# A change to a kernel

A Trainium2 kernel in raw Bass. Each change is traced through the code before it is run; then its result is given, and at the end why.

## The inputs

From the reference program:

~~~python
D_MODEL = 1024
BATCH = 1
SEQ = 256
DEPTH = 1
CHUNK = 64
Q_BLOCK = 128
POOL_WINDOWS = (2, 4, 8, 16)
N_POOL_GROUPS = len(POOL_WINDOWS)
POOL_WIDTH = D_MODEL // 2
POOL_GROUP = POOL_WIDTH // N_POOL_GROUPS
N_HEADS = 4
HEAD_DIM = D_MODEL // 16
V_HEAD_DIM = 2 * HEAD_DIM
QK_WIDTH = N_HEADS * 2 * HEAD_DIM
ATTN_WIDTH = N_HEADS * V_HEAD_DIM
ROT_DIM = HEAD_DIM // 4
ROPE_THETA = 500000.0
N_BRANCHES = 2
IN_WIDTH = POOL_WIDTH + 2 * QK_WIDTH + ATTN_WIDTH + N_BRANCHES * D_MODEL
N_EXPERTS = 32
TOP_K = 4
D_EXPERT = D_MODEL
SWIGLU_LIMIT = 7.0
SWIGLU_ALPHA = 1.702
NORM_EPS = 1e-6
kernel_name = "hybrid_pool_diffattn_moe_block"
_drawn_inputs = setup_inputs
def setup_inputs(seed: int = 0) -> dict:
    key = jax.random.key(seed)
    ks = jax.random.split(key, 26)
    f32 = jnp.float32
    nrm = lambda k, shape, sc: jax.random.normal(k, shape, f32) * sc
    L, D, E, F = DEPTH, D_MODEL, N_EXPERTS, D_EXPERT
    return {
        "x": nrm(ks[0], (BATCH, SEQ, D), 1.0),
        "mix_norm_g": 1.0 + nrm(ks[1], (L, D), 0.05),
        "w_in": nrm(ks[2], (L, D, IN_WIDTH), D ** -0.5),
        "b_branch_gate": nrm(ks[3], (L, N_BRANCHES * D), 0.02),
        "pool_w": nrm(ks[4], (L, N_POOL_GROUPS, POOL_GROUP, POOL_GROUP), POOL_GROUP ** -0.5),
        "pool_scale": 1.0 + nrm(ks[5], (L, POOL_WIDTH), 0.1),
        "pool_up": nrm(ks[6], (L, POOL_WIDTH, D), POOL_WIDTH ** -0.5),
        "q_norm_g": 1.0 + nrm(ks[7], (L, HEAD_DIM), 0.05),
        "k_norm_g": 1.0 + nrm(ks[8], (L, HEAD_DIM), 0.05),
        "lambda_q1": nrm(ks[9], (L, HEAD_DIM), 0.1),
        "lambda_k1": nrm(ks[10], (L, HEAD_DIM), 0.1),
        "lambda_q2": nrm(ks[11], (L, HEAD_DIM), 0.1),
        "lambda_k2": nrm(ks[12], (L, HEAD_DIM), 0.1),
        "subln_g": 1.0 + nrm(ks[13], (L, V_HEAD_DIM), 0.05),
        "attn_up": nrm(ks[14], (L, ATTN_WIDTH, D), ATTN_WIDTH ** -0.5),
        "w_out": nrm(ks[15], (L, D, D), D ** -0.5),
        "ffn_norm_g": 1.0 + nrm(ks[16], (L, D), 0.05),
        "router_w": nrm(ks[17], (L, D, E), D ** -0.5),
        "router_b": nrm(ks[18], (L, E), 0.01),
        "exp_w_gate": nrm(ks[19], (L, E, D, F), D ** -0.5),
        "exp_b_gate": nrm(ks[20], (L, E, F), 0.02),
        "exp_w_up": nrm(ks[21], (L, E, D, F), D ** -0.5),
        "exp_b_up": nrm(ks[22], (L, E, F), 0.02),
        "exp_w_down": nrm(ks[23], (L, E, F, D), F ** -0.5),
        "exp_b_down": nrm(ks[24], (L, E, D), 0.02),
    }
def setup_inputs(seed=0):
    import zlib
    import numpy as np
    out = dict(_drawn_inputs(seed))
    spreads = {}
    factors = {'b_branch_gate': 3.16,
     'lambda_k1': 5.419,
     'exp_b_gate': 7.054,
     'exp_b_up': 8.0,
     'exp_b_down': 6.691}
    for name, (base, spread) in spreads.items():
        noise = np.random.default_rng([zlib.crc32(name.encode()), seed]).standard_normal(out[name].shape)
        drawn = base * np.exp(spread * noise) if base else spread * noise
        out[name] = __import__('jax').numpy.asarray(drawn.astype(out[name].dtype))
    for name, factor in factors.items():
        out[name] = (out[name] * factor).astype(out[name].dtype)
    return out
~~~

## The kernel

This version passes the check below. Parts that the changes do not touch are left out, as marked.

~~~python
from contextlib import ExitStack
import numpy as np
import concourse.bass as bass
from concourse import mybir
ALU = mybir.AluOpType
ACT = mybir.ActivationFunctionType
AX = mybir.AxisListType
F32 = mybir.dt.float32
F32R = mybir.dt.float32r
BF16 = mybir.dt.bfloat16
I32 = mybir.dt.int32
U32 = mybir.dt.uint32
P = 128
D = 1024
S = 256
NT = S // P
NC = D // P
HEADS, HD, VD = 4, 64, 128
QK = HEADS * 2 * HD
POOLW = 512
NG = 4
PAD = 16
CHUNK = 64
ROT = HD // 4
# ... lines 25 to 27 left out
EPS = 1e-6
LIMIT, ALPHA = 7.0, 1.702
LAM_INIT = 0.8 - 0.6
MASKED = -1e30
HALF = 512
SLOTS = 8
PIECE = NC * HALF
BLOCK = 64
ROUNDS = S // BLOCK
UNROLL = 4
STEPS = E // UNROLL
# ... lines 39 to 45 stand in the diff
    c[:, C_TRI:C_TRI + P] = np.triu(np.ones((P, P)))
    c[:, C_ONES:C_ONES + P] = 1.0
    c[:, C_IOTA:C_IOTA + BLOCK] = np.arange(BLOCK)
    c[:, C_MINUS] = -((np.arange(P) // E) % 2)
    for g in range(NG):
        c[:, C_INV + 16 * g:C_INV + 16 * (g + 1)] = 1.0 / np.minimum(np.arange(1, 17), 2 << g)
    inv = (np.float32(500000.0) ** (-np.arange(0, ROT, 2, dtype=np.float32) / np.float32(ROT))).astype(np.float32)
    ang = np.arange(S, dtype=np.float32)[:, None] * inv[None, :]
    for t in range(NT):
# ... lines 55 to 57 left out
def build(nc, A, consts, out):
    with ExitStack() as ctx:
        def sb(name, shape, dt=F32):
            return ctx.enter_context(nc.sbuf_tensor(name, shape, dt))
        def sem(name):
            return ctx.enter_context(nc.semaphore(name))
        ps = ctx.enter_context(nc.psum_tensor("ps", [P, 8, HALF], F32))
        with ExitStack() as same_place:
            ring_r = [same_place.enter_context(nc.sbuf_tensor(f"ring_r{k}", [P, PIECE], F32R)) for k in range(SLOTS)]
        ring = sb("ring", [P, SLOTS, PIECE])
        xt = sb("xt", [P, NT, D])
        qk_tok = xt[:].rearrange("p t (w c) -> p w t c", w=2)
        con = sb("con", [P, C_WIDTH])
        cols = sb("cols", [P, R_ROWS])
        gain = sb("gain", [P, 2, 4])
        small = sb("small", [P, 256])
        with nc.sbuf_tensor("arena_r", [P, ARENA], F32R) as arena_r:
            pass
        arena = sb("arena", [P, ARENA])
# ... lines 77 to 82 stand in the diff
            at = taken[0]
            taken[0] += n
            assert taken[0] <= ARENA, taken[0]
            return arena[:, at:at + n]
        places = {}
        hT = part(NC * S).rearrange("p (c s) -> p c s", c=NC)
        places["q"] = taken[0]
        qT = part(HEADS * S).rearrange("p (h s) -> p h s", h=HEADS)
        places["k"] = taken[0]
        kT = part(HEADS * S).rearrange("p (h s) -> p h s", h=HEADS)
        places["gate"] = taken[0]
        gate = part(2 * NC * S).rearrange("p (c s) -> p c s", c=2 * NC)
        vtok = part(NT * 512).rearrange("p (t c) -> p t c", t=NT)
        places["u"] = taken[0]
        uT = part(NG * (S + PAD)).rearrange("p (g s) -> p g s", g=NG)
        places["p"] = taken[0]
        pT = part(NG * S).rearrange("p (g s) -> p g s", g=NG)
        sums = part(2 * (S + PAD)).rearrange("p (b s) -> p b s", b=2)
        prob = part(2 * 2 * S).rearrange("p (b m s) -> p b m s", b=2, m=2)
        diff = part(2 * S).rearrange("p (b s) -> p b s", b=2)
        diffT = part(2 * S).rearrange("p (b s) -> p b s", b=2)
        otok_flat = part(NT * 512)
        otok = otok_flat.rearrange("p (t c) -> p t c", t=NT)
        def pair(hi, lo, chunks):
            return tuple(arena_r[:, a:a + chunks * S].rearrange("p (c s) -> p c s", c=chunks) for a in (hi, lo))
        o_split = pair(places["q"], places["k"], HEADS)
        y_split = pair(places["u"], places["p"], NG)
        m_split = pair(places["gate"], places["gate"] + NC * S, NC)
# ... lines 111 to 116 stand in the diff
        gk = part(HD)
        poolw = part(NG * P).rearrange("p (g d) -> p g d", g=NG)
        rw = part(NC * E).rearrange("p (c e) -> p c e", c=NC)
        rb = part(E)
        h2 = hT.rearrange("p c s -> p (c s)").rearrange("p (t d) -> p t d", t=NT)
        taken[0] = NC * S
        x2T = part(NC * S).rearrange("p (c s) -> p c s", c=NC)
        h_in = part(2 * NC * BLOCK).rearrange("p (b c h s) -> p b c h s", b=2, c=4, h=2)
# ... lines 125 to 132 left out
        pickT = part(S)
# ... lines 134 to 167 left out
        ss = small[:, 0:2]
        rstd = small[:, 2:4]
        qss = small[:, 8:40].rearrange("p (i g) -> p i g", i=4)
        qrs = small[:, 40:72].rearrange("p (i g) -> p i g", i=4)
        lam2 = small[:, 136:138]
        neglam = small[:, 138:139]
        mx = small[:, 140:144].rearrange("p (b m) -> p b m", b=2)
        den = small[:, 200:216].rearrange("p (u m) -> p u m", m=2)
        rden = small[:, 216:224]
# ... lines 177 to 182 stand in the diff
        subln8 = small[:, 184:185]
        psum4 = small[:, 188:190]
        ss2 = small[:, 196:200].rearrange("p (t h) -> p t h", t=NT)
        cnt = small[0:1, 192:193]
        cnt2 = small[0:1, 194:196]
        ropeb = sb("ropeb", [P, 8, 16])
        params = ([(gq, A["q_norm_g"][0:1, :].broadcast_to([P, HD])), (gk, A["k_norm_g"][0:1, :].broadcast_to([P, HD]))]
                  + [(lamv[:, i, :], A[n][0:1, :].broadcast_to([P, HD]))
                     for i, n in enumerate(("lambda_q1", "lambda_q2", "lambda_k1", "lambda_k2"))]
                  + [(poolw, A["pool_w"][0].rearrange("g c d -> c g d")),
                     (rw, A["router_w"][0].rearrange("(c p) e -> p c e", p=P)),
                     (rb, A["router_b"][0:1, :].broadcast_to([P, E]))])
        rows = [(R_MIXG, A["mix_norm_g"].rearrange("l (c p) -> (l c) p", p=P)),
                (R_BGATE, A["b_branch_gate"].rearrange("l (c p) -> (l c) p", p=P)),
                (R_PSCALE, A["pool_scale"].rearrange("l (c p) -> (l c) p", p=P)),
                (R_SUBLN, A["subln_g"]),
                (R_FFNG, A["ffn_norm_g"].rearrange("l (c p) -> (l c) p", p=P))]
        PARAMS = len(params)
        slot_in = [sem(f"slot_in{i}") for i in range(SLOTS)]
        piece_done = sem("piece_done")
        zero_col = sem("zero_col")
        x_in = [sem(f"x_in{t}") for t in range(NT)]
# ... lines 205 to 210 stand in the diff
        dve_step = sem("dve_step")
        pool_step = sem("pool_step")
        cols_T = sem("cols_T")
        cols_ready = sem("cols_ready")
# ... lines 215 to 221 stand in the diff
        h_lo = sem("h_lo")
        w_hi = sem("w_hi")
        w_lo = sem("w_lo")
        y_hi = sem("y_hi")
        strip_done = sem("strip_done")
        strip_free = [sem("strip_free0"), sem("strip_free1")]
        qk_var = sem("qk_var")
        qk_std = sem("qk_std")
# ... lines 230 to 293 left out
        w_in = A["w_in"][0].rearrange("(c p) n -> p c n", p=P)
        w_out = A["w_out"][0].rearrange("(c p) n -> p c n", p=P)
# ... lines 296 to 299 left out
        front = ([w_in[:, :, 512 + 512 * i:1024 + 512 * i] for i in range(3)] + [w_in[:, :, 0:512]]
                 + [w_in[:, :, 2048 + 512 * i:2560 + 512 * i] for i in range(2)]
                 + [whole(A["pool_up"][0])]
                 + [w_in[:, :, 3072 + 512 * i:3584 + 512 * i] for i in range(2)]
                 + [whole(A["attn_up"][0])] + [cut(w_out, 0), cut(w_out, 1)])
        Q_P, K_P, V_P, U_P, GA_P, PUP_P, GB_P, AUP_P, WO_P = 0, 1, 2, 3, 4, 6, 7, 9, 10
        FRONT = len(front)
# ... lines 307 to 309 left out
        LAND, HIS, H_SLOT = 4, 3, 7
        SPLIT = [K_P, V_P, U_P, GA_P, GA_P + 1, PUP_P, GB_P, GB_P + 1, AUP_P, WO_P, WO_P + 1]
        def hi_slot(n):
            return LAND + SPLIT.index(n) % HIS
        GB1, WO1 = GB_P + 1, WO_P + 1
        ORDER = [GB1 % LAND, H_SLOT, AUP_P % LAND, hi_slot(AUP_P), WO_P % LAND, hi_slot(WO_P), WO1 % LAND, hi_slot(WO1)]
        LEFT_BY = [GB1, GB1, AUP_P, AUP_P, WO_P, WO_P, WO1, WO1]
        assert sorted(ORDER) == list(range(SLOTS))
        BEFORE = [len([n for n in range(FRONT) if n % LAND == k]) for k in ORDER]
        def as_chunks(ap, wide):
            return ap.rearrange("p (c n) -> p c n", c=4 if wide else NC)
        def front_slot(n, wide=False):
            return as_chunks(ring[:, n % LAND, :], wide)
        def split_piece(n):
            return ring_r[hi_slot(n)][:], ring_r[n % LAND][:]
        def split_slot(n, wide=False):
            return tuple(as_chunks(ap, wide) for ap in split_piece(n))
        def slot(n):
            return as_chunks(ring[:, ORDER[n % SLOTS], :], True)
        h_split = tuple(ring_r[H_SLOT][:, NC * S * i:NC * S * (i + 1)].rearrange("p (c s) -> p c s", c=NC)
# ... lines 330 to 337 left out
        strips = ([("qkv", i) for i in range(6)] + [("u", g) for g in range(NG)]
                  + [("gate", c) for c in range(NC - 1)] + [("group", i) for i in range(2)] + [("gate", NC - 1)]
                  + [("pup", c) for c in range(NC)] + [("gate", NC + c) for c in range(NC)]
# ... lines 341 to 349 left out
            eng.wait_ge(strip_free[strip_no[s] % 2], strip_no[s] // 2 + 1)
        def front_piece_free(eng, n):
            last = {Q_P: ("qkv", 1), K_P: ("qkv", 3), V_P: ("qkv", 5), U_P: ("u", 3), GA_P: ("gate", 3),
                    GA_P + 1: ("gate", 7), PUP_P: ("pup", NC - 1), GB_P: ("gate", 11), GB_P + 1: ("gate", 15),
                    AUP_P: ("aup", NC - 1)}
            if n in last:
                strip_wait(eng, last[n])
            else:
# ... lines 358 to 369 stand in the diff
                    front_piece_free(sp, n - LAND)
                sp.dma_start(front_slot(n, wide=src.shape[1] == 4), src).then_inc(slot_in[n % LAND], 16)
                if n == PUP_P + LAND:
                    for k, name in enumerate(("exp_b_gate", "exp_b_up", "exp_b_down")):
                        for row in range(4):
                            half = row // 2
                            sp.dma_start(bias_raw[E * row:E * (row + 1), k, :],
                                         A[name][0][:, HALF * half:HALF * (half + 1)]).then_inc(bias_in, 16)
                if n == GB_P + 1:
                    sp.wait_ge(qk_T, 4)
                    for t in range(NT):
                        sp.dma_start(xt[:, t, :], A["x"][0, P * t:P * (t + 1), :]).then_inc(x_again, 16)
            def expert_pieces(step, at, first=False):
                for j in range(UNROLL):
                    for m, name in enumerate(("exp_w_gate", "exp_w_up", "exp_w_down")):
                        w = A[name][0].rearrange("e (h p c) n -> p e h (c n)", h=2, p=P)
                        for half in range(2):
                            n = PIECES_PER_EXPERT * j + 2 * m + half
                            if first and n < SLOTS:
                                front_piece_free(sp, LEFT_BY[n])
                            else:
                                sp.wait_ge(piece_done, at * (UNROLL * PIECES_PER_EXPERT) + (n - SLOTS + 1))
                            src = w[:, bass.ds(step * UNROLL + j, 1), half:half + 1, :]
                            src = src.rearrange("p e h n -> p (e h n)")
                            sp.dma_start(ring[:, ORDER[n % SLOTS], :], src).then_inc(slot_in[ORDER[n % SLOTS]], 16)
            expert_pieces(0, 0, first=True)
            with sp.Fori(1, STEPS) as step:
                expert_pieces(step, step)
            sp.wait_ge(rounds_ready, 1)
            rounds = sp.value_load(rounds_i[0:1, 0:1], min_val=1, max_val=ROUNDS)
            with sp.If(rounds > 1):
                with sp.Fori(1, rounds) as r:
                    with sp.Fori(0, STEPS) as step:
                        expert_pieces(step, r * STEPS + step)
            for t in range(NT):
                for half in range(2):
                    part_cols = slice(HALF * half, HALF * (half + 1))
                    sp.wait_ge(out_ready, 2 * t + half + 1)
                    sp.dma_start(out[0, P * t:P * (t + 1), part_cols], xt[:, t, part_cols]).then_inc(out_done, 16)
            sp.wait_ge(out_done, 16 * 2 * NT)
        @block.tensor
        def _(pe):
            mm, tr = nc.tensor.matmul, nc.tensor.transpose
            ALL = slice(None)
            def piece_wait(n):
                pe.wait_ge(slot_in[n % LAND], 16 * (n // LAND + 1))
# ... lines 416 to 418 left out
            def mm3(dst, a, b, start, stop):
                mm(dst, a[0], b[1], start=start, stop=False)
                mm(dst, a[1], b[0], start=False, stop=False)
                return mm(dst, a[0], b[0], start=False, stop=stop)
            def both(ops, *at):
                return tuple(ap[at] for ap in ops)
            def strip_start(s):
                n = strip_no[s]
# ... lines 427 to 455 stand in the diff
                        if t == 0 and c % 2 == 0:
                            split_wait(piece, c // 2)
                        last = mm3(strip_bank(s), both(h_split, ALL, c, tokens), both(split_slot(piece), ALL, c),
                                   start=(c == 0), stop=(c == NC - 1))
                    last.then_inc(strip_done, 1)
            for w in range(2):
                pe.wait_ge(qk_ready, NT * (w + 1))
                for t in range(NT):
                    for h in range(HEADS):
                        last = tr(ps[:, 4 + 2 * w + t, P * h:P * (h + 1)], qk_tok[:, w, t, P * h:P * (h + 1)], ident)
                    last.then_inc(qk_T, 1)
            def by_channel(s, piece, cc):
                strip_start(s)
                columns = slice(P * cc, P * (cc + 1))
                dst = strip_bank(s)[:, 0:S]
                for c in range(NC):
                    if cc == 0 and c % 2 == 0:
                        split_wait(piece, c // 2)
                    last = mm3(dst, both(split_slot(piece), ALL, c, columns), both(h_split, ALL, c),
# ... lines 475 to 478 left out
            def gate_strip(c):
                by_channel(("gate", c), (GA_P if c < NC else GB_P) + (c % NC) // 4, c % 4)
            def group_maps():
                pe.wait_ge(par_in, 16 * PARAMS)
                pe.wait_ge(pooled, NG)
                for i in range(2):
                    s = ("group", i)
                    strip_start(s)
                    for g in range(2):
                        last = mm(strip_bank(s)[:, S * g:S * (g + 1)], poolw[:, 2 * i + g, :], pT[:, 2 * i + g, :],
# ... lines 489 to 493 left out
            for step in range(STEPS_ATT):
                if step < len(units):
# ... lines 496 to 503 left out
                    for m in range(2):
                        b = 4 + 2 * (step % 2) + m
                        rows = slice(HD * m, HD * (m + 1))
                        mm(ps[:, b, 0:keys], qT[rows, h, P * t:P * (t + 1)], kT[rows, h, 0:keys],
                           start=True, stop=True)
                    for m in range(2):
                        b = 4 + 2 * (step % 2) + m
                        last = mm(ps[:, b, keys - CHUNK:keys], mask_q[:], mask_k[:],
# ... lines 512 to 516 left out
                if 1 <= step <= len(units):
# ... lines 518 to 521 left out
                    for kc in range(t + 1):
                        last = tr(ps[:, 2, P * kc:P * (kc + 1)], diff[:, (step - 1) % 2, P * kc:P * (kc + 1)], ident)
                    last.then_inc(diff_T, 1)
                if step >= 2:
# ... lines 526 to 532 left out
                    for kc in range(t + 1):
                        last = mm(ps[:, 3, VD * h:VD * (h + 1)], diffT[:, step % 2, P * kc:P * (kc + 1)],
                                  vtok[:, kc, VD * h:VD * (h + 1)], start=(kc == 0), stop=(kc == t))
                    last.then_inc(o_done, 1)
            def up(kind, piece, src):
                for m in range(NC):
                    strip_start((kind, m))
                    for k in range(4):
                        if m == 0:
                            split_wait(piece, k)
# ... lines 543 to 600 left out
            for b in range(4):
                mm(ps[:, b, :], zrow[:, 0:P], zrow[:], start=True, stop=True)
            pe.wait_ge(chosen_ready, 1)
            mm(ps[:, 5, 0:E], tri, chosen[:, 0, :], start=True, stop=True)
            mm(ps[:, 5, E:2 * E], ones, chosen[:, 0, :], start=True, stop=False)
            mm(ps[:, 5, E:2 * E], tri, chosen[:, 1, :], start=False, stop=True).then_inc(rank_done, 1)
            for t in range(NT):
                last = mm(ps[0:1, 7, 0:E], ones[:, 0:1], chosen[:, t, :], start=(t == 0), stop=(t == NT - 1))
            last.then_inc(rank_done, 1)
            def gather(buf):
                for t in range(NT):
                    for half in range(2):
                        last = mm(ps[BLOCK * half:BLOCK * (half + 1), 6, :], pick[:, buf, t, :],
                                  h2[:, t, HALF * half:HALF * (half + 1)], start=(t == 0), stop=(t == NT - 1))
                last.then_inc(gathered, 1)
            def turn(bank, src):
                for c in range(4):
                    last = tr(ps[:, bank, P * c:P * (c + 1)], src[:, P * c:P * (c + 1)], ident)
                return last
            def scatter(signal=None):
                for t in range(NT):
                    for half in range(2):
                        rows = slice(BLOCK * half, BLOCK * (half + 1))
                        last = mm(ps[:, 2 * t + half, :], pickT[rows, P * t:P * (t + 1)], y_e[rows, :],
# ... lines 625 to 636 left out
            with pe.Fori(0, rounds) as r:
                with pe.Fori(0, STEPS) as step:
                    done = (r * STEPS + step) * UNROLL
                    landed = (r * STEPS + step) * (16 * UNROLL * PIECES_PER_EXPERT // SLOTS)
                    for j in range(UNROLL):
                        buf = j % 2
                        def product(k, bank, src):
                            n = PIECES_PER_EXPERT * j + k
                            pe.wait_ge(slot_in[ORDER[n % SLOTS]], landed + 16 * (BEFORE[n % SLOTS] + n // SLOTS + 1))
                            for c in range(4):
                                for half in range(2):
                                    last = mm(ps[BLOCK * half:BLOCK * (half + 1), bank, :], src[:, c, k % 2, :],
# ... lines 649 to 651 left out
                        def biases(k, bank):
                            mm(ps[:, bank, :], this_e[:, buf].rearrange("p h s -> p (h s)"), bias_rows[:, k, :],
# ... lines 654 to 668 left out
                        for t in range(NT):
                            last = tr(ps[:, 5, P * t:P * (t + 1)], pickw[:, buf, t].rearrange("p h s -> p (h s)"), ident)
# ... lines 671 to 673 left out
                        pe.wait_ge(actT_ready, done + (j + 1))
                        biases(2, 7)
                        product(4, 7, actT)
                        product(5, 7, actT)
            pe.wait_ge(pickT_ready, rounds * E + 1)
            pe.wait_ge(y_ready, rounds * E + 1)
            scatter(signal=scattered)
        @block.scalar
# ... lines 682 to 696 stand in the diff
                    act.wait_ge(slot_in[n % LAND], 16 * (n // LAND + 1))
                    if k >= HIS:
                        front_piece_free(act, SPLIT[k - HIS])
                hi, _lo = split_piece(n)
                nc.scalar.copy(quarter(hi, q), quarter(ring[:, n % LAND, :], q)).then_inc(w_hi, 1)
            def hi_parts(n):
                for q in range(PARTS):
# ... lines 704 to 712 stand in the diff
                if i == 2:
                    hi_parts(V_P)
                s = ("qkv", i)
                strip_wait(act, s)
                if t == 0 and w == 0:
                    act.wait_ge(h_T, 4)
                nc.scalar.copy(qk_tok[:, w, t, :], strip_bank(s))
                if i >= 2:
                    act.wait_ge(qk_var, i - 1)
                strip_release(fn(squares[:, i % 2, :], strip_bank(s), ACT.Square), s)
                act.wait_ge(qk_var, i + 1)
                fn(qrs[:, i, :], qrs[:, i, :], ACT.Sqrt).then_inc(qk_std, 1)
            hi_parts(U_P)
            for t in range(NT):
                s = ("qkv", 4 + t)
                strip_wait(act, s)
                strip_release(nc.scalar.copy(vtok[:, t, :], strip_bank(s)), s)
# ... lines 730 to 732 left out
            fn(lam2, lam2, ACT.Exp).then_inc(lam_exp, 1)
            for t in range(NT):
                act.wait_ge(qk_T, t + 1)
                nc.scalar.copy(qT[:, :, P * t:P * (t + 1)],
                               ps[:, 4 + t, :].rearrange("p (h s) -> p h s", h=HEADS)).then_inc(q_moved, 1)
            def u_copy(g):
                s = ("u", g)
                strip_wait(act, s)
                strip_release(nc.scalar.copy(uT[:, g, PAD:], strip_bank(s)[:, 0:S]), s)
            def gate_tanh(c):
                s = ("gate", c)
                strip_wait(act, s)
                strip_release(fn(gate[:, c, :], strip_bank(s)[:, 0:S], ACT.Tanh, bias=hgate[:, c:c + 1], scale=0.5), s)
            def group_hi():
                for i in range(2):
                    s = ("group", i)
                    strip_wait(act, s)
                    if i == 0:
                        act.wait_ge(pooled, NG)
                    for g in range(2):
                        last = fn(y_split[0][:, 2 * i + g, :], strip_bank(s)[:, S * g:S * (g + 1)], ACT.Copy,
                                  scale=phalf[:, 2 * i + g:2 * i + g + 1])
# ... lines 755 to 760 left out
            def head_squares(t):
                act.wait_ge(o_done, HEADS * (t + 1))
                if t == 0:
                    nc.scalar.copy(otok[:, t, :], ps[:, 3, :])
                fn(junk[:, t, 0:HALF], ps[:, 3, :], ACT.Square).then_inc(o_ready, 1)
            for step in range(STEPS_ATT):
                b = step % 2
                if step < len(units):
# ... lines 769 to 771 left out
                    for m in range(2):
                        fn(prob[:, b, m, 0:keys], ps[:, 4 + 2 * b + m, 0:keys], ACT.Exp, bias=mx[:, b, m:m + 1],
# ... lines 774 to 777 left out
                if 1 <= step <= len(units):
                    t, h = units[step - 1]
                    act.wait_ge(diff_T, step)
                    nc.scalar.copy(diffT[:, (step - 1) % 2, 0:P * (t + 1)], ps[:, 2, 0:P * (t + 1)]).then_inc(diffT_ready, 1)
# ... lines 782 to 788 left out
            fn(ors, ors, ACT.Sqrt).then_inc(o_std, 1)
# ... lines 790 to 793 left out
            for t in range(NT):
                act.wait_ge(o_T, t + 1)
                fn(o_split[0][:, :, P * t:P * (t + 1)], ps[:, 2 + t, :].rearrange("p (h s) -> p h s", h=HEADS), ACT.Copy,
                   scale=subln8).then_inc(o_hi, 1)
# ... lines 798 to 801 left out
            for m in range(NC):
                act.wait_ge(merged, m + 1)
                nc.scalar.copy(m_split[0][:, m, :], gate[:, NC + m, :]).then_inc(m_hi, 1)
            act.wait_ge(bias_in, 16 * 12)
            nc.scalar.copy(bias_rows, bias_raw).then_inc(bias_hi, 1)
            def squares2(t, half):
# ... lines 808 to 810 left out
                fn(junk2[t], xt[:, t, HALF * half:HALF * (half + 1)], ACT.Square,
                   accum_out=ss2[:, t, half:half + 1]).then_inc(x2_sq, 1)
            def root2(t):
                act.wait_ge(x2_var, t + 1)
                act.wait_ge(x2_sq, wo_count(t, 1))
                fn(rstd[:, t:t + 1], ss2[:, t, 1:2], ACT.Sqrt, scale=1.0 / D, bias=ss[:, t:t + 1]).then_inc(x2_std, 1)
# ... lines 817 to 821 left out
            nc.scalar.copy(x2T[:, 4:8, 0:P], ps[:, 1, :].rearrange("p (c s) -> p c s", c=4)).then_inc(x2T_odd, 1)
# ... lines 823 to 825 left out
            fn(topw[:], topw[:], ACT.Exp).then_inc(top_exp, 1)
            act.wait_ge(gathered, 1)
            nc.scalar.copy(h_got, ps[:, 6, :]).then_inc(hg_ready, 1)
            act.wait_ge(rounds_ready, 1)
            rounds = act.value_load(rounds_i[0:1, 0:1], min_val=1, max_val=ROUNDS)
            with act.Fori(0, rounds) as r:
                with act.Fori(0, STEPS) as step:
                    done = (r * STEPS + step) * UNROLL
                    for j in range(UNROLL):
                        act.wait_ge(g_ready, done + (j + 1))
                        fn(sig, g1, ACT.Sigmoid, scale=ALPHA).then_inc(sig_ready, 1)
                        act.wait_ge(gathered, done + (j + 2))
                        nc.scalar.copy(h_got, ps[:, 6, :]).then_inc(hg_ready, 1)
                        act.wait_ge(act_T, done + (j + 1))
                        nc.scalar.copy(actT.rearrange("p c h s -> p (c h s)"), ps[:, 7, :]).then_inc(actT_ready, 1)
                        act.wait_ge(pick_T, done + (j + 1))
                        nc.scalar.copy(pickT, ps[:, 5, 0:S]).then_inc(pickT_ready, 1)
                        act.wait_ge(piece_done, done * PIECES_PER_EXPERT + (PIECES_PER_EXPERT * j + 6))
                        nc.scalar.copy(y_e, ps[:, 7, :]).then_inc(y_ready, 1)
        @block.gpsimd
        def _(pool):
            steps = [0]
            def own(ins):
                steps[0] += 1
                ins.then_inc(pool_step, 1)
                pool.wait_ge(pool_step, steps[0])
            gp = nc.gpsimd
            own(gp.memset(uT[:, :, 0:PAD], 0.0))
# ... lines 854 to 860 left out
            for g in range(NG):
                strip_read(pool, ("u", g))
                cur = uT[:, g, :]
                for k in range(g + 1):
                    lo, shift = (2 << k) - 1, 1 << k
                    nxt = sums[:, k % 2, :]
                    own(gp.tensor_tensor(nxt[:, lo:], cur[:, lo:], cur[:, lo - shift:S + PAD - shift], ALU.add))
                    cur = nxt
                gp.tensor_scalar(pT[:, g, 16:], cur[:, PAD + 16:], 1.0 / (2 << g), None, ALU.mult)
                own(gp.tensor_tensor(pT[:, g, 0:16], cur[:, PAD:PAD + 16], con[:, C_INV + 16 * g:C_INV + 16 * g + 16],
                                     ALU.mult))
                gp.tensor_tensor(pT[:, g, :], pT[:, g, :], uT[:, g, PAD:], ALU.subtract).then_inc(pooled, 1)
            for m in range(NC):
                pool.wait_ge(m_hi, m + 1)
                gp.tensor_tensor(m_split[1][:, m, :], gate[:, NC + m, :], m_split[0][:, m, :].bitcast(F32),
# ... lines 876 to 880 left out
        @block.vector
        def _(dve):
            v = nc.vector
            steps = [0]
            def own(ins):
                steps[0] += 1
                ins.then_inc(dve_step, 1)
                dve.wait_ge(dve_step, steps[0])
# ... lines 889 to 914 stand in the diff
                dve.wait_ge(w_hi, PARTS * SPLIT.index(n) + q + 1)
                hi, lo = split_piece(n)
                minus(quarter(lo, q), quarter(ring[:, n % LAND, :], q), quarter(hi, q)).then_inc(w_lo, 1)
            def lo_parts(n):
                for q in range(PARTS):
                    lo_part(n, q)
            for t in range(NT):
# ... lines 922 to 928 stand in the diff
            own(v.tensor_tensor(lamv[:, 0:2, :], lamv[:, 0:2, :], lamv[:, 2:4, :], ALU.mult))
            v.tensor_reduce(lam2, lamv[:, 0:2, :], AX.X, ALU.add).then_inc(lam_sum, 1)
            for i in range(4):
                w, t = divmod(i, NT)
                if i == 2:
# ... lines 934 to 940 stand in the diff
                own(v.tensor_tensor(z, z, wide(qrs[:, i, :], [P, 8, HD], 2), ALU.mult))
                own(v.tensor_tensor(z, z, wide((gq, gk)[w], [P, 8, HD], 1), ALU.mult))
                cosb = wide(con[:, C_COS + 8 * t:C_COS + 8 * t + 8], [P, 8, 8], 1)
                sinb = wide(con[:, C_SIN + 8 * t:C_SIN + 8 * t + 8], [P, 8, 8], 1)
                v.tensor_tensor(ropeb[:, :, 0:8], z[:, :, 8:16], sinb, ALU.mult)
                own(v.tensor_tensor(ropeb[:, :, 8:16], z[:, :, 0:8], sinb, ALU.mult))
                v.tensor_tensor(z[:, :, 0:8], z[:, :, 0:8], cosb, ALU.mult)
                own(v.tensor_tensor(z[:, :, 8:16], z[:, :, 8:16], cosb, ALU.mult))
                own(v.tensor_tensor(z[:, :, 0:8], z[:, :, 0:8], ropeb[:, :, 0:8], ALU.subtract))
                v.tensor_tensor(z[:, :, 8:16], z[:, :, 8:16], ropeb[:, :, 8:16], ALU.add).then_inc(qk_ready, 1)
# ... lines 951 to 956 left out
            own(v.tensor_tensor(neglam, lam2[:, 1:2], lam2[:, 0:1], ALU.subtract))
            own(v.tensor_scalar(neglam, neglam, -LAM_INIT, None, ALU.add))
            def head_sums(t):
                dve.wait_ge(o_ready, t + 1)
                return v.tensor_reduce(oss[:, HEADS * t:HEADS * (t + 1)],
                                       junk[:, t, 0:HALF].rearrange("p (h d) -> p h d", h=HEADS), AX.X, ALU.add)
# ... lines 963 to 966 left out
            for step in range(len(units)):
# ... lines 968 to 973 left out
                own(v.reciprocal(rden[:, step:step + 1], den[:, step, 1:2]))
                own(v.scalar_tensor_tensor(out=ratio[:, step:step + 1], in0=den[:, step, 0:1], scalar=neglam,
                                           in1=rden[:, step:step + 1], op0=ALU.mult, op1=ALU.mult))
                v.scalar_tensor_tensor(out=diff[:, b, 0:keys], in0=prob[:, b, 1, 0:keys], scalar=ratio[:, step:step + 1],
                                       in1=prob[:, b, 0, 0:keys], op0=ALU.mult, op1=ALU.add).then_inc(diff_ready, 1)
# ... lines 979 to 981 left out
            v.scalar_tensor_tensor(out=oeps, in0=den[:, :, 0], scalar=EPS, in1=den[:, :, 0], op0=ALU.mult, op1=ALU.mult)
            for i in range(2):
                s = ("group", i)
                dve.wait_ge(y_hi, i + 1)
                for g in range(2):
                    k = 2 * i + g
                    last = v.scalar_tensor_tensor(out=y_split[1][:, k, :], in0=strip_bank(s)[:, S * g:S * (g + 1)],
                                                  scalar=phalf[:, k:k + 1],
                                                  in1=y_split[0][:, k, :].bitcast(F32), op0=ALU.mult, op1=ALU.subtract)
                strip_release(last, s)
            lo_part(GB_P, 1)
            own(head_sums(1))
            v.scalar_tensor_tensor(out=ors, in0=oss, scalar=1.0 / VD, in1=oeps, op0=ALU.mult, op1=ALU.add).then_inc(o_var, 1)
            def head_norms():
                dve.wait_ge(o_std, 1)
                own(v.reciprocal(ors, ors))
                for t in range(NT):
                    z = otok[:, t, :].rearrange("p (h d) -> p h d", h=HEADS)
                    full = ps[:, 3, :].rearrange("p (h d) -> p h d", h=HEADS) if t else z
                    v.tensor_tensor(z, full, wide(ors[:, HEADS * t:HEADS * (t + 1)], [P, HEADS, VD], 2),
                                    ALU.mult).then_inc(o_normed, 1)
            for m in range(NC):
                s = ("pup", m)
                strip_wait(dve, s)
                strip_read(dve, ("gate", m))
                strip_release(v.scalar_tensor_tensor(out=gate[:, m, :], in0=gate[:, m, :], scalar=1.0,
                                                     in1=strip_bank(s)[:, 0:S], op0=ALU.add, op1=ALU.mult), s)
# ... lines 1009 to 1014 left out
            for t in range(NT):
                dve.wait_ge(o_hi, t + 1)
                part_t = (slice(None), slice(None), slice(P * t, P * (t + 1)))
                v.scalar_tensor_tensor(out=o_split[1][part_t], in0=ps[:, 2 + t, :].rearrange("p (h s) -> p h s", h=HEADS),
                                       scalar=subln8, in1=o_split[0][part_t].bitcast(F32), op0=ALU.mult,
                                       op1=ALU.subtract).then_inc(o_lo, 1)
            lo_parts(WO_P)
            for m in range(NC):
                s = ("aup", m)
                strip_wait(dve, s)
                strip_read(dve, ("gate", NC + m))
                strip_release(v.scalar_tensor_tensor(out=gate[:, NC + m, :], in0=gate[:, NC + m, :], scalar=1.0,
                                                     in1=strip_bank(s)[:, 0:S], op0=ALU.add, op1=ALU.mult), s)
                strip_read(dve, s)
                v.tensor_tensor(gate[:, NC + m, :], gate[:, m, :], gate[:, NC + m, :], ALU.add).then_inc(merged, 1)
            lo_parts(WO_P + 1)
            dve.wait_ge(bias_hi, 1)
            v.scalar_tensor_tensor(out=bias_rows, in0=bias_rows.bitcast(F32), scalar=con[:, C_MINUS:C_MINUS + 1],
                                   in1=bias_raw, op0=ALU.mult, op1=ALU.add).then_inc(bias_ready, 1)
            by_row = ident.rearrange("p (h q e) -> p h q e", h=2, q=2)
            v.tensor_tensor(of_expert, by_row[:, :, 0, :], by_row[:, :, 1, :], ALU.add)
            v.tensor_tensor(rw, rw, wide(cols[:, R_FFNG:R_FFNG + NC], [P, NC, E], 2), ALU.mult).then_inc(rw_ready, 1)
            dve.wait_ge(x_again, 16 * NT)
            def residual(t, half):
                dve.wait_ge(wo_done, wo_count(t, half))
                z = xt[:, t, HALF * half:HALF * (half + 1)]
                v.tensor_tensor(z, z, ps[:, 4 + 2 * t + half, :], ALU.add).then_inc(x2_ready, 1)
            def first_half(t):
                dve.wait_ge(x2_sq, wo_count(t, 0))
                v.tensor_scalar(ss[:, t:t + 1], ss2[:, t, 0:1], 1.0 / D, EPS, ALU.mult, ALU.add).then_inc(x2_var, 1)
# ... lines 1045 to 1050 left out
            def normed(t):
                for half in range(2):
                    part_cols = slice(HALF * half, HALF * (half + 1))
                    v.tensor_scalar(h2[:, t, part_cols].rearrange("q (c p) -> q p c", c=4),
                                    xt[:, t, part_cols].rearrange("q (p c) -> q p c", c=4), rstd[:, t:t + 1], None,
                                    ALU.mult).then_inc(h2_ready, 1)
# ... lines 1057 to 1065 left out
            v.tensor_copy(x2T[:, 4:8, P:S], ps[:, 3, :].rearrange("p (c s) -> p c s", c=4)).then_inc(x2T_last, 1)
# ... lines 1067 to 1085 left out
            v.tensor_reduce(chosen, eq4.rearrange("p t k e -> p t e k"), AX.X, ALU.add).then_inc(chosen_ready, 1)
# ... lines 1087 to 1100 left out
            def name_expert(e, buf):
                v.tensor_copy(this_e[:, buf], of_expert[:, :, bass.ds(e, 1)].broadcast_to([P, 2, BLOCK])).then_inc(pick_ready, 1)
# ... lines 1103 to 1112 left out
            v.scalar_tensor_tensor(out=rounds_i[:], in0=cnt, scalar=3.0 * BLOCK, in1=cnt2[:, 1:2],
                                   op0=ALU.is_gt, op1=ALU.add).then_inc(rounds_ready, 1)
# ... lines 1115 to 1125 left out
            def gathered_in(buf):
                v.tensor_tensor(h_in[:, buf], ps[:, 6, :].rearrange("p (c h s) -> p c h s", c=4, h=2),
                                wide(gain[:].rearrange("p h c -> p c h"), [P, 4, 2, BLOCK], 3),
                                ALU.mult).then_inc(h_in_ready, 1)
# ... lines 1130 to 1134 left out
            with dve.Fori(0, rounds) as r:
                with dve.Fori(0, STEPS) as step:
                    done = (r * STEPS + step) * UNROLL
                    after = ((step + 1) & (STEPS - 1)) * UNROLL
                    for j in range(UNROLL):
# ... lines 1140 to 1146 left out
                        v.tensor_tensor(gs, g1, sig, ALU.mult).then_inc(expert_step, 1)
# ... lines 1148 to 1150 left out
                        v.scalar_tensor_tensor(out=act_out.rearrange("q (c p) -> q p c", c=4),
                                               in0=u1.rearrange("q (p c) -> q p c", c=4), scalar=1.0,
                                               in1=gs.rearrange("q (p c) -> q p c", c=4), op0=ALU.add,
                                               op1=ALU.mult).then_inc(act_ready, 1)
                        dve.wait_ge(h_turned, done + (j + 2))
                        gathered_in(1 - j % 2)
            for t in range(NT):
                for half in range(2):
                    dve.wait_ge(scattered, 2 * t + half + 1)
                    z = xt[:, t, HALF * half:HALF * (half + 1)]
                    v.tensor_tensor(z, z, ps[:, 2 * t + half, :], ALU.add).then_inc(out_ready, 1)
# ... lines 1162 to 1179 left out
~~~

## The check

Each version is built for the chip and then run in the instruction-level simulator with its race detector on. The run must end, and the outputs must be finite and agree with the reference within bounds. A version can fail by a data race, a semaphore race, a deadlock, NaN or inf, wrong values, a read of memory that it has not written, or a refusal by the build. The simulator fills memory that was never written with NaN and refuses most reads of bytes that still belong to an earlier tile.

## Change 1, to the kernel above

~~~diff
--- before.py
+++ after.py
@@ -39,7 +39,7 @@
 PIECES_PER_EXPERT = 6
 ARENA = 16400
 C_IDENT, C_TRI, C_ONES, C_IOTA, C_INV, C_COS, C_SIN, C_MINUS, C_WIDTH = 0, 128, 256, 384, 448, 512, 528, 544, 545
-R_MIXG, R_BGATE, R_PSCALE, R_SUBLN, R_FFNG, R_ROWS = 0, 8, 24, 28, 29, 37
+R_MIXG, R_BGATE, R_PSCALE, R_SUBLN, R_FFNG, R_ROWS = 0, 32, 48, 52, 53, 61
 def shape_constants():
     c = np.zeros((P, C_WIDTH), np.float32)
     c[:, C_IDENT:C_IDENT + P] = np.eye(P)
@@ -77,6 +77,7 @@
         ident = con[:, C_IDENT:C_IDENT + P]
         tri = con[:, C_TRI:C_TRI + P]
         ones = con[:, C_ONES:C_ONES + P]
+        ones_f = ones
         iota = con[:, C_IOTA:C_IOTA + BLOCK]
         taken = [0]
         def part(n):
@@ -111,6 +112,8 @@
         prow = otok_flat[:, 0:P]
         lamv = otok_flat[:, P:P + 4 * HD].rearrange("p (i d) -> p i d", i=4)
         squares = prob.rearrange("p b m s -> p b (m s)")
+        h_normed = gate[:, 0:NC, :]
+        diag = sums.rearrange("p b s -> p (b s)")[:, 0:NT * P].rearrange("p (t s) -> p t s", t=NT)
         junk = gate[:, NC:, :].rearrange("p (t c) s -> p t (c s)", t=NT)
         first_end = taken[0]
         gq = part(HD)
@@ -177,6 +180,8 @@
         ratio = small[:, 224:232]
         oeps = small[:, 232:240]
         phalf = small[:, 240:244]
+        var = small[:, 244:246]
+        qeps = small[:, 246:248]
         oss = small[:, 152:160]
         ors = small[:, 160:168]
         hgate = small[:, 168:184]
@@ -205,6 +210,12 @@
         x_again = sem("x_again")
         con_in = sem("con_in")
         rows_in = sem("rows_in")
+        mix_in = sem("mix_in")
+        q_in = [sem(f"q_in{q}") for q in range(3)]
+        mix_ready = sem("mix_ready")
+        diag_ready = sem("diag_ready")
+        spread = sem("spread")
+        normed_T = sem("normed_T")
         gain_in = sem("gain_in")
         par_in = sem("par_in")
         out_done = sem("out_done")
@@ -215,7 +226,6 @@
         x_sq = sem("x_sq")
         x_var = sem("x_var")
         x_std = sem("x_std")
-        h_ready = sem("h_ready")
         h_T = sem("h_T")
         hT_ready = sem("hT_ready")
         h_hi = sem("h_hi")
@@ -358,12 +368,17 @@
                 eng.wait_ge(wo_done, wo_count(1, n - WO_P))
         @block.sync
         def _(sp):
-            for t in range(NT):
-                sp.dma_start(xt[:, t, :], A["x"][0, P * t:P * (t + 1), :]).then_inc(x_in[t], 16)
-            for r0, src in rows:
-                sp.dma_start(prow[r0:r0 + src.shape[0], :], src).then_inc(rows_in, 16)
+            sp.dma_start(xt[:, 0, :], A["x"][0, 0:P, :]).then_inc(x_in[0], 16)
+            r0, src = rows[0]
+            sp.dma_start(prow[r0:r0 + src.shape[0], :], src).then_inc(mix_in, 16)
+            sp.dma_start(xt[:, 1, :], A["x"][0, P:S, :]).then_inc(x_in[1], 16)
+            for q in range(3):
+                sp.dma_start(front_slot(Q_P)[:, 2 * q:2 * q + 2, :], front[Q_P][:, 2 * q:2 * q + 2, :]).then_inc(q_in[q], 16)
+            sp.dma_start(front_slot(Q_P)[:, 6:8, :], front[Q_P][:, 6:8, :]).then_inc(slot_in[Q_P % LAND], 16)
             for n, src in enumerate(front):
-                if n == 1:
+                if n == Q_P:
+                    continue
+                if n == V_P:
                     for dst, par in params:
                         sp.dma_start(dst, par).then_inc(par_in, 16)
                 if n >= LAND:
@@ -427,29 +442,42 @@
                 if n >= 2:
                     pe.wait_ge(strip_free[n % 2], n // 2)
             pe.wait_ge(con_in, 16)
-            pe.wait_ge(rows_in, 16 * 5)
-            tr(ps[:, 0, 0:R_ROWS], prow[0:R_ROWS, :], ident[0:R_ROWS, 0:R_ROWS]).then_inc(cols_T, 1)
-            for t in range(NT):
-                pe.wait_ge(h_ready, t + 1)
+            pe.wait_ge(mix_in, 16)
+            tr(ps[:, 6, 0:NC], prow[0:NC, :], ident[0:NC, 0:NC]).then_inc(cols_T, 1)
+            for t in range(NT):
+                pe.wait_ge(x_in[t], 16)
                 for q in range(2):
                     for c in range(4):
                         last = tr(ps[:, 2 + 2 * t + q, P * c:P * (c + 1)],
                                   xt[:, t, P * (4 * q + c):P * (4 * q + c + 1)], ident)
                     last.then_inc(h_T, 1)
-            pe.wait_ge(cols_ready, 1)
+            pe.wait_ge(rows_in, 16 * 4)
+            tr(ps[:, 6, R_BGATE:R_ROWS], prow[R_BGATE:R_ROWS, :],
+               ident[R_BGATE:R_ROWS, R_BGATE:R_ROWS]).then_inc(cols_T, 1)
+            def q_wait(q):
+                if q < 3:
+                    pe.wait_ge(q_in[q], 16)
+                else:
+                    piece_wait(Q_P)
             for i, piece in enumerate((Q_P, K_P, V_P)):
                 for t in range(NT):
                     s = ("qkv", 2 * i + t)
                     strip_start(s)
                     tokens = slice(P * t, P * (t + 1))
-                    if piece == Q_P:
-                        piece_wait(piece)
-                        pe.wait_ge(hT_ready, 2 * t + 2)
+                    if piece == Q_P and t == 1:
+                        pe.wait_ge(diag_ready, NT)
+                        for k in range(NT):
+                            last = mm(ps[:, 7, P * k:P * (k + 1)], ones_f, diag[:, k, :], start=True, stop=True)
+                        last.then_inc(spread, 1)
                     elif piece == K_P and t == 0:
                         pe.wait_ge(h_hi, 4)
                         pe.wait_ge(h_lo, 4)
                     for c in range(NC):
                         if piece == Q_P:
+                            if c % 4 == 0:
+                                pe.wait_ge(hT_ready, 2 * t + c // 4 + 1)
+                            if t == 0 and c % 2 == 0:
+                                q_wait(c // 2)
                             last = mm(strip_bank(s), hT[:, c, tokens], front_slot(piece)[:, c, :],
                                       start=(c == 0), stop=(c == NC - 1))
                             continue
@@ -682,15 +710,16 @@
         def _(act):
             fn = nc.scalar.activation
             act.dma_start(con[:], consts).then_inc(con_in, 16)
+            for r0, src in rows[1:]:
+                act.dma_start(prow[r0:r0 + src.shape[0], :], src).then_inc(rows_in, 16)
             act.dma_start(gain[:], A["ffn_norm_g"].rearrange("l (h p c) -> p (l h) c", h=2, p=P)).then_inc(gain_in, 16)
             act.wait_ge(zero_col, 1)
             fn(scrap[:, 1:2], scrap[:, 0:1], ACT.Sqrt)
             for t in range(NT):
                 act.wait_ge(x_in[t], 16)
                 fn(junk[:, t, :], xt[:, t, :], ACT.Square, accum_out=ss[:, t:t + 1]).then_inc(x_sq, 1)
-            for t in range(NT):
                 act.wait_ge(x_var, t + 1)
-                fn(rstd[:, t:t + 1], rstd[:, t:t + 1], ACT.Sqrt).then_inc(x_std, 1)
+                fn(rstd[:, t:t + 1], var[:, t:t + 1], ACT.Sqrt).then_inc(x_std, 1)
             def hi_part(n, q):
                 k = SPLIT.index(n)
                 if q == 0:
@@ -704,9 +733,9 @@
                     hi_part(n, q)
             for t in range(NT):
                 for q in range(2):
-                    act.wait_ge(hT_ready, 2 * t + q + 1)
+                    act.wait_ge(normed_T, 2 * t + q + 1)
                     place = (slice(None), slice(4 * q, 4 * q + 4), slice(P * t, P * (t + 1)))
-                    nc.scalar.copy(h_split[0][place], hT[place]).then_inc(h_hi, 1)
+                    nc.scalar.copy(h_split[0][place], h_normed[place]).then_inc(h_hi, 1)
             hi_parts(K_P)
             for i in range(4):
                 w, t = divmod(i, NT)
@@ -889,26 +918,37 @@
             def wide(col, shape, axis):
                 return col.unsqueeze(axis).broadcast_to(shape)
             v.memset(scrap[:, 0:1], 1.0).then_inc(zero_col, 1)
+            dve.wait_ge(cols_T, 1)
+            v.tensor_copy(cols[:, 0:NC], ps[:, 6, 0:NC]).then_inc(mix_ready, 1)
+            dve.wait_ge(mix_ready, 1)
             for t in range(NT):
                 dve.wait_ge(x_sq, t + 1)
-                v.tensor_scalar(rstd[:, t:t + 1], ss[:, t:t + 1], 1.0 / D, EPS, ALU.mult, ALU.add).then_inc(x_var, 1)
-            for t in range(NT):
-                dve.wait_ge(x_std, t + 1)
-                own(v.reciprocal(rstd[:, t:t + 1], rstd[:, t:t + 1]))
-                v.tensor_scalar(xt[:, t, :], xt[:, t, :], rstd[:, t:t + 1], None, ALU.mult).then_inc(h_ready, 1)
-            dve.wait_ge(cols_T, 1)
-            v.tensor_copy(cols[:], ps[:, 0, 0:R_ROWS]).then_inc(cols_ready, 1)
-            dve.wait_ge(cols_ready, 1)
-            v.tensor_scalar(hgate, cols[:, R_BGATE:R_BGATE + 2 * NC], 0.5, None, ALU.mult)
-            v.tensor_scalar(phalf, cols[:, R_PSCALE:R_PSCALE + NG], 0.5, None, ALU.mult)
-            own(v.tensor_scalar(subln8, cols[:, R_SUBLN:R_SUBLN + 1], 0.5 * (1.0 - LAM_INIT), None, ALU.mult))
-            for t in range(NT):
+                v.tensor_scalar(var[:, t:t + 1], ss[:, t:t + 1], 1.0 / D, EPS, ALU.mult, ALU.add).then_inc(x_var, 1)
                 for q in range(2):
                     dve.wait_ge(h_T, 2 * t + q + 1)
                     v.tensor_tensor(hT[:, 4 * q:4 * q + 4, P * t:P * (t + 1)],
                                     ps[:, 2 + 2 * t + q, :].rearrange("p (c s) -> p c s", c=4),
                                     wide(cols[:, R_MIXG + 4 * q:R_MIXG + 4 * q + 4], [P, 4, P], 2),
                                     ALU.mult).then_inc(hT_ready, 1)
+            dve.wait_ge(x_std, NT)
+            own(v.reciprocal(rstd, rstd))
+            for t in range(NT):
+                v.tensor_scalar(diag[:, t, :], ident, rstd[:, t:t + 1], None, ALU.mult).then_inc(diag_ready, 1)
+            dve.wait_ge(x_var, NT)
+            own(v.tensor_scalar(qeps, var, EPS, None, ALU.mult))
+            dve.wait_ge(cols_T, 2)
+            v.tensor_copy(cols[:, R_BGATE:], ps[:, 6, R_BGATE:R_ROWS]).then_inc(cols_ready, 1)
+            dve.wait_ge(cols_ready, 1)
+            v.tensor_scalar(hgate, cols[:, R_BGATE:R_BGATE + 2 * NC], 0.5, None, ALU.mult)
+            v.tensor_scalar(phalf, cols[:, R_PSCALE:R_PSCALE + NG], 0.5, None, ALU.mult)
+            own(v.tensor_scalar(subln8, cols[:, R_SUBLN:R_SUBLN + 1], 0.5 * (1.0 - LAM_INIT), None, ALU.mult))
+            dve.wait_ge(hT_ready, 2 * NT)
+            dve.wait_ge(spread, 1)
+            for t in range(NT):
+                for q in range(2):
+                    place = (slice(None), slice(4 * q, 4 * q + 4), slice(P * t, P * (t + 1)))
+                    v.tensor_tensor(h_normed[place], hT[place], wide(ps[:, 7, P * t:P * (t + 1)], [P, 4, P], 1),
+                                    ALU.mult).then_inc(normed_T, 1)
             def minus(dst, whole_ap, hi):
                 return v.tensor_tensor(dst, whole_ap, hi.bitcast(F32), ALU.subtract)
             def lo_part(n, q):
@@ -922,7 +962,7 @@
                 for q in range(2):
                     dve.wait_ge(h_hi, 2 * t + q + 1)
                     place = (slice(None), slice(4 * q, 4 * q + 4), slice(P * t, P * (t + 1)))
-                    minus(h_split[1][place], hT[place], h_split[0][place]).then_inc(h_lo, 1)
+                    minus(h_split[1][place], h_normed[place], h_split[0][place]).then_inc(h_lo, 1)
             lo_parts(K_P)
             dve.wait_ge(par_in, 16 * PARAMS)
             v.tensor_scalar(gq, gq, HD ** -0.5, None, ALU.mult)
@@ -934,7 +974,12 @@
                     lo_parts(V_P)
                 strip_read(dve, ("qkv", i))
                 own(v.tensor_reduce(qss[:, i, :], squares[:, i % 2, :].rearrange("p (g d) -> p g d", d=HD), AX.X, ALU.add))
-                v.tensor_scalar(qrs[:, i, :], qss[:, i, :], 1.0 / HD, EPS, ALU.mult, ALU.add).then_inc(qk_var, 1)
+                if w == 0:
+                    v.scalar_tensor_tensor(out=qrs[:, i, :], in0=qss[:, i, :], scalar=1.0 / HD,
+                                           in1=qeps[:, t:t + 1].broadcast_to([P, 8]), op0=ALU.mult,
+                                           op1=ALU.add).then_inc(qk_var, 1)
+                else:
+                    v.tensor_scalar(qrs[:, i, :], qss[:, i, :], 1.0 / HD, EPS, ALU.mult, ALU.add).then_inc(qk_var, 1)
                 dve.wait_ge(qk_std, i + 1)
                 own(v.reciprocal(qrs[:, i, :], qrs[:, i, :]))
                 z = qk_tok[:, w, t, :].rearrange("p (g d) -> p g d", d=HD)
~~~

### Trace

1. The diff in order.
 - Row offsets: R_MIXG stays 0, R_BGATE moves to 32, R_PSCALE to 48, R_SUBLN to 52, R_FFNG to 53, R_ROWS to 61.
 - New views: `ones_f`, `h_normed` (gate chunks 0 to 7), `diag` (first 256 columns of `sums`), `var` (small 244:246), `qeps` (246:248).
 - Semaphores: mix_in, q_in[3], mix_ready, diag_ready, spread and normed_T are added. h_ready is removed.
 - SP: x and mix rows are interleaved, Q_P is loaded in four parts, and the params move before V_P.
 - PE: a mix transpose and a later rows transpose both go to bank 6, x is transposed raw, and a ones-times-diag product goes to bank 7. The cols_ready wait goes.
 - ACT: row DMAs are added, the root reads `var`, and the hi copies read `h_normed`.
 - DVE: hT = xᵀ·g unnormalised, then diag, qeps, columns, h_normed, and a q variance that uses qeps.

2. Row layout. The mix rows fill prow[0:8] and the rest prow[32:61]: 32+16=48, 48+4=52, 52+1=53, 53+8=61. Both operands of the second transpose start at partition 32 and hold 29 rows, within one row group. Rows 8 to 31 are never written; are they read? The first transpose takes `prow[0:NC, :]` and the second `prow[R_BGATE:R_ROWS, :]`. Columns 8 to 31 of `cols` are in no printed read. This closes.

3. DMA counts. `rows[1:]` has four entries, so rows_in reaches 64 and PE waits 16*4. mix_in reaches 16. Q_P's first three parts each have a semaphore, and only the last part increments slot_in[0], by 16. Piece 4 in that slot still waits for 32. With t=0, q_wait runs at c=0,2,4,6 with q=0,1,2,3, each before its two chunks are read. Every part has one semaphore, so no partial count can satisfy a wait.

4. Algebra. The hT product gives q_raw = q·sqrt(var), with var = mean(x²)+EPS. The required factor is 1/sqrt(mean(q_raw²)/1 + EPS·var), and `qeps = var*EPS` is added to qss/HD. For i=0,1, w=0 and t=i, with tokens on partitions, so `qeps[:, t:t+1]` fits. K and V use h_normed. For those, onesᵀ·diag gives rstd[s] in column s on every partition, and the broadcast on axis 1 multiplies [chunk, token]. The values agree.

5. Scale chain. ACT reads var after x_var t+1 and writes rstd. DVE waits x_std 2, runs its reciprocal under `own`, and writes diag twice. PE waits diag_ready 2 before the bank 7 products. Each has start=True on its own 128 columns; the PSUM page says start clears bits and not data, so the first result stays. The VectorE multiply has one PSUM input, ps bank 7, and hT in SBUF, which is legal.

6. Deadlock check. DVE waits cols_T 1, then x_sq 1, h_T 1 and 2, then the t=1 set. PE reaches h_T 1 to 4 with only DMA waits. PE strip 0 needs hT_ready 1, 2; strip 1 needs diag_ready 2, which DVE issues before its wait on spread. DVE's cols_T 2 comes before PE strip 0. ACT waits normed_T, then copies K parts, then takes strip 0; PE needs strip_free[0] only at strip 2. No cycle exists.

7. Buffer reuse. `junk` uses gate chunks 8 to 15 and h_normed chunks 0 to 7, so they do not meet. gate_tanh overwrites h_normed; its strips follow PE's h_lo 4 wait, which follows DVE's last read, and ACT's own reads come earlier. diag lies in `sums`; Pool first writes sums after strip u 0, which follows the PE spread. Lines 854 to 860 are left out and nothing is assumed about them. qk_tok covers xt: ACT waits h_T 4, and DVE no longer reads xt there. small ends at 256, above 248.

8. Removed waits. PE's cols_ready wait protected bank 0 before strip 0; bank 0 no longer holds the columns. h_ready protected the DVE normalisation of xt; PE now waits x_in[t]. Bank 7 is rewritten at w=1, t=1 after qk_ready, which follows the DVE h_normed reads. Banks 2 to 5 are read before their next writes for the same reason. What covers bank 6?

9. Bank 6. PE writes `tr(ps[:, 6, 0:NC], ...).then_inc(cols_T, 1)`. DVE waits cols_T 1 and reads `v.tensor_copy(cols[:, 0:NC], ps[:, 6, 0:NC]).then_inc(mix_ready, 1)`. PE later writes `tr(ps[:, 6, R_BGATE:R_ROWS], ...)`, to the same bank on all 128 partitions. Between its two writes, PE waits x_in[0], x_in[1] and rows_in 64. Those come from DMAs issued by SP and ACT with no wait on DVE. mix_ready is awaited only by DVE: `dve.wait_ge(mix_ready, 1)`. Could another semaphore carry the order? h_T and cols_T are PE's own increments; hT_ready is awaited by PE only after the second transpose. No edge puts the DVE copy before that write.

10. Bytes in that pair. The copy reads columns 0 to 7 and the transpose writes columns 32 to 60, so the bytes are disjoint and the values would survive in the likely timing, where sixteen transposes intervene. The Trainium skill's PSUM page says a TensorE write and a VectorE read on one bank and quadrant collide even at disjoint columns, and that guarding goes by bank. A delayed DVE copy can overlap the second transpose. Only a check that compares exact bytes alone, or overlap in actual time alone, would miss the pair.

11. The second copy. It waits cols_T 2, and the next PE write to bank 6 is the w=1, t=0 transpose after qk_ready 4, so it is ordered. The fault is confined to the first copy.

12. Weighing. Values, counts, buffer reuse and progress hold. The one open place is the unordered pair in bank 6, DVE's mix copy against PE's row transpose, present early and independent of the data. The forecast is a PSUM bank conflict reported as a data race, with some chance that disjoint columns let it through.

Verdict before the run: it fails with a data race (chance of passing: 35 in 100).

### Result

The version failed with a data race.

~~~text
PsumBankConflict: PSUM bank conflict (core 0): PE WRITE(ps) and the earlier PE WRITE(ps) both use PSUM bank 6, partitions 0-31, and nothing orders them: the earlier instruction is PE instruction #1 and engine PE is only synchronized with PE instructions through #0. PSUM collision: two Tensor Engine matmuls from different row tiles (stationary operands at SBUF partitions 0 and 32, tiling mode 32x128) write the same PSUM bank quadrant (partitions 0-127 and 0-127) without ordering. The PE array runs different row tiles of one tiling mode concurrently; on trn2 this is NRT error 1004 (PSUM_COLLISION) at 4 or more fp32 columns per matmul and silently wrong sums at 1-2 columns.
Prior Instruction I-474 :  PE Matmult wait:S[mix_in]>=16 out=[dt.float32@ps_set+3072:[[4096, 128], [1, 8]]] in=[dt.float32@con_set:[[545, 8], [1, 8]], dt.float32@arena_set+13920:[[16400, 8], [1, 128]]] start_tensor_calc=True stop_tensor_calc=True is_transpose=True tile_size=(32, 128) tile_position=(0, 0)  update:S[cols_T]++1
Current Instruction I-494 :  PE Matmult wait:S[rows_in]>=64 out=[dt.float32@ps_set+3104:[[4096, 128], [1, 29]]] in=[dt.float32@con_set+17472:[[545, 29], [1, 29]], dt.float32@arena_set+538720:[[16400, 29], [1, 128]]] start_tensor_calc=True stop_tensor_calc=True is_transpose=True tile_size=(32, 128) tile_position=(32, 0)  update:S[cols_T]++1
~~~

## Trying a fix

The message names two PE writes: I-474, the transpose of `prow[0:NC, :]` at tile position (0, 0), and I-494, that of `prow[R_BGATE:R_ROWS, :]` at (32, 0). Both write bank 6. The move of R_BGATE from 8 to 32 and the choice of bank 6 twice set this off: queue order does not order different row tiles of one tiling mode, and PE waits only on x_in and rows_in between them. Steps 9 and 10 found the DVE copy against I-494, not this pair. With these two row tiles kept in bank 6, a repair must put I-474's completion before I-494, and must order DVE's bank 6 read against I-494. A PE wait on `mix_ready` supplies both, since the copy follows `cols_T` 1. Another bank would separate them but may need fresh ordering against that bank's other writes. No other printed pair of partial row tiles in this prologue shares a bank.

~~~diff
--- before.py
+++ after.py
@@ -452,4 +452,5 @@
                                   xt[:, t, P * (4 * q + c):P * (4 * q + c + 1)], ident)
                     last.then_inc(h_T, 1)
+            pe.wait_ge(mix_ready, 1)
             pe.wait_ge(rows_in, 16 * 4)
             tr(ps[:, 6, R_BGATE:R_ROWS], prow[R_BGATE:R_ROWS, :],
~~~

The chain is first transpose, cols_T 1, DVE copy, mix_ready 1, second transpose, so both bank 6 pairs are ordered. DVE raises mix_ready after only its memset and cols_T 1, before any wait on h_T or x_sq, so no cycle appears. The count is one and nothing else increments it. The remaining risk is a second fault that the early stop hid, in the new scale chain or in left-out lines, but the trace's buffer and value steps recount well. Chance of passing: 83 in 100.

The patched version passed the check.

The run confirms the patched version, which was not run on a chip. The patch cures the fault: the added wait orders the second transpose after the first one's completion and after DVE's copy, and both pairs need ordering. It gives up the second transpose's freedom to run before that copy. Another place is bank 0 for the second transpose, with the `cols_ready` wait before strip 0, as the original kernel had; that is not tested.

## Why change 1 failed

The deciding rule, from the message and the Trainium skill's PSUM page, is that different row tiles of one tiling mode must not write one bank and quadrant without ordering, whichever columns they write. The original kernel made a single transpose of all 37 rows, into bank 0, and PE waited for `cols_ready` before the first strip.

Chip harm is unclear: the skill's PSUM page gives error 1004 for such an overlap, yet sixteen full-array transposes lie between the two writes.

The trace in hindsight. The outcome was reached by a different pair. Step 9 set PE's second bank 6 write against DVE's copy; the message sets that write against PE's own first one. Step 2 noted "within one row group" for the second transpose but did not compare it with the first at partition 0. Step 11, "The fault is confined to the first copy", is false: the two PE writes conflict as well. The order it claims for the second copy holds. Step 12, "The one open place", is false likewise: two pairs in bank 6 were open. The DVE pair was unordered by the printed waits, though the message does not name it; the patched version orders it with the same wait on `mix_ready`. Step 7 leaves lines 854 to 860 unresolved.

To carry over. When a change splits one transpose into pieces at different start partitions, compare each piece's row tile, destination bank and quadrants with those of the other TensorE writes. Where two writes from different row tiles of one tiling mode share a bank and a quadrant, look for a completion wait or an explicit drain between them; disjoint columns or queue order do not meet the rule.
